# A change to a kernel

A Trainium2 kernel in Tile for eight cores. Each change is traced through the code before it is run; then its result is given, and at the end why.

## The inputs

From the reference program:

~~~python
D_MODEL = 2048
BATCH = 1
SEQ = 512
DEPTH = 1
CHUNK = 64
Q_BLOCK = 128
MIX_WIDTH = D_MODEL
HG_WIDTH = MIX_WIDTH // 2
SB_WIDTH = MIX_WIDTH - HG_WIDTH
HG_HEAD_DIM = 128
HG_HEADS = HG_WIDTH // HG_HEAD_DIM
SB_HEAD_DIM = 128
SB_HEADS = SB_WIDTH // SB_HEAD_DIM
D_FF = -(-(8 * D_MODEL) // (3 * 256)) * 256
IN_COLS = 4 * HG_WIDTH + 3 * SB_WIDTH
IN_SPLITS = (HG_WIDTH, 2 * HG_WIDTH, 3 * HG_WIDTH, 4 * HG_WIDTH,
             4 * HG_WIDTH + SB_WIDTH, 4 * HG_WIDTH + 2 * SB_WIDTH)
N_MOD = 6
EPS = 1e-6
TINY = 1e-30
kernel_name = "hymba_hgrn2_stickbreaking_adaln_trunk"
_drawn_inputs = setup_float32
def setup_float32(seed: int = 0) -> dict:
    key = jax.random.key(0)
    ks = jax.random.split(key, 16)
    f32 = jnp.float32
    def normal(k, shape, scale):
        return jax.random.normal(k, shape, f32) * scale
    def gain(k, shape):
        return 1.0 + 0.02 * jax.random.normal(k, shape, f32)
    return {
        'x': normal(ks[0], (BATCH, SEQ, D_MODEL), 1.0),
        'c': normal(ks[1], (BATCH, D_MODEL), 1.0),
        'norm1_g': gain(ks[2], (DEPTH, D_MODEL)),
        'w_in': normal(ks[3], (DEPTH, D_MODEL, IN_COLS), D_MODEL ** -0.5),
        'hg_lb_logits': normal(ks[4], (DEPTH, HG_WIDTH), 0.5),
        'hg_out_g': gain(ks[5], (DEPTH, HG_WIDTH)),
        'sb_q_g': gain(ks[6], (DEPTH, SB_HEAD_DIM)),
        'sb_k_g': gain(ks[7], (DEPTH, SB_HEAD_DIM)),
        'sb_out_g': gain(ks[8], (DEPTH, SB_WIDTH)),
        'w_out': normal(ks[9], (DEPTH, MIX_WIDTH, D_MODEL), MIX_WIDTH ** -0.5),
        'norm2_g': gain(ks[10], (DEPTH, D_MODEL)),
        'w_ffn_in': normal(ks[11], (DEPTH, D_MODEL, 2 * D_FF), D_MODEL ** -0.5),
        'w_ffn_out': normal(ks[12], (DEPTH, D_FF, D_MODEL), D_FF ** -0.5),
        'w_ada': normal(ks[13], (DEPTH, D_MODEL, N_MOD * D_MODEL), 0.5 * D_MODEL ** -0.5),
        'b_ada': normal(ks[14], (DEPTH, N_MOD * D_MODEL), 0.01),
    }
def setup_float32(seed=0):
    import zlib
    import numpy as np
    out = dict(_drawn_inputs(seed))
    spreads = {}
    factors = {'norm1_g': 8.0,
     'hg_out_g': 8.0,
     'sb_q_g': 8.0,
     'sb_k_g': 8.0,
     'sb_out_g': 8.0,
     'norm2_g': 8.0,
     'b_ada': 4.489}
    for name, (base, spread) in spreads.items():
        noise = np.random.default_rng([zlib.crc32(name.encode()), seed]).standard_normal(out[name].shape)
        drawn = base * np.exp(spread * noise) if base else spread * noise
        out[name] = jnp.asarray(drawn.astype(out[name].dtype))
    for name, factor in factors.items():
        out[name] = (out[name] * factor).astype(out[name].dtype)
    return out
def setup_inputs():
    return {k: jnp.asarray(v).astype(jnp.bfloat16) for k, v in setup_float32(0).items()}
~~~

## The kernel

This version passes the check below. Parts that the changes do not touch are left out, as marked.

~~~python
import numpy as np
import ml_dtypes
import concourse.bass as bass
import concourse.tile as tile
from concourse import mybir
BF = mybir.dt.bfloat16
F32 = mybir.dt.float32
U16 = mybir.dt.uint16
AF = mybir.ActivationFunctionType
OP = mybir.AluOpType
D = 2048
T = 512
FF = 5632
FFC = FF // 8
EPS = 1e-6
LN_TINY = -69.07755278982137
LEVELS = (128, 64, 32, 16, 8, 4, 2, 1)
SMALL = (16, 8, 4, 2, 1, 0)
SYNC = mybir.DependencyInfo(mybir.DependencyClass.Sync, mybir.DependencyReason.DATA)
GROUP = [list(range(8))]
def input_shard_spec():
    return {}
# ... lines 23 to 25 left out
    ident = (p == q).astype(np.float32)
# ... lines 27 to 39 left out
def kernel(tc, ins, outs):
    nc = tc.nc
    V, S, G, PE, SP = nc.vector, nc.scalar, nc.gpsimd, nc.tensor, nc.sync
# ... lines 43 to 47 left out
    with es:
        es.enter_context(tc.manual_schedule(engines={mybir.EngineType.PE, mybir.EngineType.SP}))
        P0 = es.enter_context(tc.sbuf_pool(name="p0", bufs=1))
        PA_cm = tc.sbuf_pool(name="pa", bufs=1)
        pa = PA_cm.__enter__()
        PM_cm = tc.sbuf_pool(name="pm", bufs=1)
        PM = PM_cm.__enter__()
        PS = es.enter_context(tc.psum_pool(name="ps", bufs=1))
        BUFS = {"mm": 3, "mx": 4, "acc": 1}
        def ps(shape, dt, tag, name):
            return PS.tile(shape, dt, tag=tag, bufs=BUFS[tag], name=name)
        def after(load, inst):
            tc.add_manual_dep(load.ins, inst.ins.name, SYNC, reason="keep the DMA engines free for the exchange")
        consts = P0.tile([128, 4 * 128 + 192], BF, name="consts")
        ident = consts[:, 0:128]
# ... lines 63 to 66 left out
        ones = P0.tile([128, 128], BF, name="ones")
        neg1 = P0.tile([128, 128], BF, name="neg1")
        onesf = P0.tile([8, 128], F32, name="onesf")
        eps = P0.tile([128, 1], F32, name="eps")
        identf = P0.tile([128, 128], F32, name="identf")
# ... lines 72 to 75 left out
        wout = P0.tile([128, 16, 256], BF, name="wout")
        every_o = P0.tile([128, 2, 8, 512], BF, name="every_o")
        every_x = P0.tile([128, 2, 8, 512], BF, name="every_x")
        every_mod = P0.tile([128, 8, 4], F32, name="every_mod")
        every_sh2 = P0.tile([128, 8, 2], BF, name="every_sh2")
        st_all = P0.tile([8, 2, 256], F32, name="st_all")
        vb = P0.tile([6, 256], BF, name="vb")
        n1rows = P0.tile([2, 128], BF, name="n1rows")
        vrows = P0.tile([6, 128], BF, name="vrows")
        VB = P0.tile([128, 14], F32, name="VB")
        VT = P0.tile([128, 6], F32, name="VT")
        modv = P0.tile([128, 12], F32, name="modv")
        A2 = P0.tile([128, 2], F32, name="A2")
        xoT = P0.tile([128, 2, T], BF, name="xoT")
        xo = P0.tile([128, 4, 256], BF, name="xo")
        g2bc = P0.tile([128, 256], F32, name="g2bc")
        csil = P0.tile([128, 16], BF, name="csil")
        crows = P0.tile([16, 128], BF, name="crows")
        SP.dma_start(out=crows[:], in_=ins["c"][0].rearrange("(a p) -> a p", p=128))
        S.dma_start(out=consts[:], in_=table[:, :])
        S.dma_start(out=vb[:], in_=ins["b_ada"][0].rearrange("(j x) -> j x", j=6)[:, bass.ds(pid * 256, 256)])
        S.dma_start(out=n1rows[:], in_=ins["norm1_g"][0, bass.ds(pid * 256, 256)].rearrange("(a p) -> a p", p=128))
        S.preload_act_table_set("natural_log_exp_and_others")
        cc_cm = tc.collective(
            replica_groups=GROUP,
            shared_outs=[every_mod[:], every_sh2[:], every_o[:], every_x[:], st_all[:]],
            sems=12)
        cc = cc_cm.__enter__()
        MOD, SH2, ST0, OO, XX = 0, 1, 2, 4, 8
        def gather(coll, dst, src, sem, pattern="R p f -> S p R f"):
            coll.remote_dma_broadcast_einops(dst, src, remote_sem=coll.sems[sem], repeat=pattern)
            coll.wait_inc(coll.sems[sem], 16, acquire=[dst])
        xt = [pa.tile([128, D], BF, tag="xt", bufs=4, name=f"xt{tb}") for tb in range(4)]
        w1 = pa.tile([128, 16, 7, 128], BF, name="w1")
        hT = pa.tile([128, 16, T], BF, name="hT")
        w_src = ins["w_in"][0].rearrange("(k p) c -> p k c", p=128)
        order = [1, 0, 5, 4, 2, 6, 3]
        ada_src = ins["w_ada"][0].rearrange("(k p) c -> p k c", p=128)
        ada = {}
        def load_ada(j, pool=pa, tag="ada", bufs=2):
            ada[j] = pool.tile([128, 16, 256], BF, tag=tag, bufs=bufs, name=f"ada{j}")
            return SP.dma_start(out=ada[j][:], in_=ada_src[:, :, bass.ds(pid * 256 + j * D, 256)])
        def load_w(c):
            return SP.dma_start(out=w1[:, :, c, :], in_=w_src[:, :, bass.ds(pid * 128 + order[c] * 1024, 128)])
        for tb in range(4):
            SP.dma_start(out=xt[tb][:], in_=ins["x"][0, tb * 128:(tb + 1) * 128, :])
        load_ada(1)
        load_ada(0)
        load_w(0)
        PTs = []
        for H in range(2):
            t = PM.tile([128, 2, 128], BF, name=f"PT{H}")
            G.memset(t[:], 0.0)
            PTs.append(t)
        pvc = ps([128, 16], BF, "acc", "pvc")
        PE.transpose(pvc[:], crows[:], ident[0:16, 0:16])
        cT = P0.tile([128, 16], F32, name="cT")
        V.tensor_copy(cT[:], pvc[:])
        ce = P0.tile([128, 16], F32, name="ce")
        S.activation(ce[:], cT[:], AF.Exp, scale=-1.0)
        V.tensor_scalar(ce[:], ce[:], 1.0, None, OP.add)
        V.reciprocal(ce[:], ce[:])
        V.tensor_tensor(csil[:], ce[:], cT[:], OP.mult)
        V.tensor_copy(identf[:], ident)
        pv = ps([128, 14], BF, "acc", "pv")
        for i in range(2):
            PE.transpose(pv[:, 6 * i:6 * i + 6], vb[:, i * 128:(i + 1) * 128], ident[0:6, 0:6])
        PE.transpose(pv[:, 12:14], n1rows[:], ident[0:2, 0:2])
        V.tensor_copy(VB[:], pv[:])
        n1g = VB[:, 12:14]
        b_of = lambda j: VB[:, 0:12].rearrange("p (i j) -> p j i", j=6)[:, j, :]
        n2g, hg_g, sb_g, sbk_g = VT[:, 0:2], VT[:, 2:3], VT[:, 3:4], VT[:, 5:6]
        sbq_g = P0.tile([128, 1], F32, name="sbq_g")
        def mod(j):
            pm = ps([128, 2], F32, "acc", f"pm{j}")
            for i in range(2):
                for k in range(16):
                    PE.matmul(pm[:, i:i + 1], lhsT=ada[j][:, k, i * 128:(i + 1) * 128], rhs=csil[:, k:k + 1],
                              start=k == 0, stop=k == 15)
            V.tensor_tensor(modv[:, 2 * j:2 * j + 2], pm[:], b_of(j), OP.add)
            return modv[:, 2 * j:2 * j + 2]
        junk = PM.tile([128, D], BF, name="junk")
        def x_stats(tb):
            ss = PM.tile([128, 1], F32, tag="ss", bufs=2, name=f"ss{tb}")
            if tb % 2 == 0:
                S.activation(junk[:], xt[tb][:], AF.Square, accum_out=ss[:])
            else:
                V.scalar_tensor_tensor(hT[:, 0:8, 256:512] if tb == 1 else hT[:, 8:16, 256:512],
                                       xt[tb][:].rearrange("p (a f) -> p a f", a=8), 1.0, xt[tb][:].rearrange("p (a f) -> p a f", a=8),
                                       OP.mult, OP.mult, accum_out=ss[:])
            r = PM.tile([128, 1], F32, tag="rs", bufs=2, name=f"r{tb}")
            S.activation(r[:], ss[:], AF.Ln, bias=eps[:], scale=1.0 / D)
            S.activation(r[:], r[:], AF.Exp, scale=-0.5)
            V.tensor_scalar(xt[tb][:], xt[tb][:], r[:], None, OP.mult)
        for H in range(2):
            x_stats(2 * H)
            x_stats(2 * H + 1)
            for kg in range(4):
                pt = ps([128, 4, 256], BF, "mx", f"pt{H}{kg}")
                for kk in range(4):
                    for tb in range(2):
                        PE.transpose(pt[:, kk, tb * 128:(tb + 1) * 128], xt[2 * H + tb][:, (kg * 4 + kk) * 128:(kg * 4 + kk + 1) * 128], ident)
                dst = hT[:, kg * 4:kg * 4 + 4, H * 256:(H + 1) * 256]
                if kg % 2 == 0:
                    S.activation(dst, pt[:], AF.Copy)
                else:
                    V.tensor_copy(dst, pt[:])
        send_mod = P0.tile([128, 4], F32, name="send_mod")
        sc1 = mod(1)
        V.scalar_tensor_tensor(send_mod[:, 0:2], sc1, 1.0, n1g, OP.add, OP.mult)
        sh1 = mod(0)
        sent = V.tensor_copy(send_mod[:, 2:4], sh1)
        gather(cc, every_mod[:], send_mod[:], MOD)
        after(load_w(1), sent)
        for c in range(2, 4):
            load_w(c)
        SP.dma_start(out=vrows[0:2, :], in_=ins["norm2_g"][0, bass.ds(pid * 256, 256)].rearrange("(a p) -> a p", p=128))
        SP.dma_start(out=vrows[2:3, :], in_=ins["hg_out_g"][0:1, bass.ds(pid * 128, 128)])
        SP.dma_start(out=vrows[3:4, :], in_=ins["sb_out_g"][0:1, bass.ds(pid * 128, 128)])
        SP.dma_start(out=vrows[4:5, :], in_=ins["sb_q_g"][0:1, :])
        SP.dma_start(out=vrows[5:6, :], in_=ins["sb_k_g"][0:1, :])
        for c in range(4, 7):
            load_w(c)
        SP.dma_start(out=wout[:], in_=ins["w_out"][0].rearrange("(k p) c -> p k c", p=128)[:, :, bass.ds(pid * 256, 256)])
        SP.dma_start(out=xo[:], in_=ins["x"][0].rearrange("(a p) c -> p a c", p=128)[:, :, bass.ds(pid * 256, 256)])
        load_ada(2)
        load_ada(4)
        for k in range(16):
            a1, s1 = every_mod[:, k // 2, (k % 2):(k % 2) + 1], every_mod[:, k // 2, 2 + (k % 2):3 + (k % 2)]
            if k % 3 == 1:
                S.activation(hT[:, k, :], hT[:, k, :], AF.Identity, bias=s1, scale=a1)
            else:
                V.tensor_scalar(hT[:, k, :], hT[:, k, :], a1, s1, OP.mult, OP.add)
        def proj(p, c, lo, hi, ks=range(16)):
            for k in ks:
                PE.matmul(p, lhsT=w1[:, k, c, :], rhs=hT[:, k, lo:hi], start=k == 0, stop=k == 15)
        st = {}
        def silu(dst, p, n, nm):
            a = PM.tile([128, n], F32, tag=f"sa{n}", bufs=1 if n == 512 else 2, name=f"sa{nm}")
            V.tensor_scalar(a[:], p[:], -1.0, 40.0, OP.mult, OP.min)
            S.activation(a[:], a[:], AF.Exp)
            S.activation(a[:], a[:], AF.Ln, bias=1.0)
            S.activation(a[:], a[:], AF.Exp, scale=-1.0)
            V.tensor_tensor(dst, p[:], a[:], OP.mult)
        pf = ps([128, T], F32, "mm", "pf")
        proj(pf[:], 0, 0, T)
        a = PM.tile([128, T], F32, name="fa")
# ... lines 223 to 225 left out
        mn = PM.tile([128, T], F32, name="mn")
        V.tensor_scalar(mn[:], pf[:], LN_TINY, 0.0, OP.max, OP.min)
        kx = PM.tile([128, T], F32, name="kx")
        V.tensor_scalar(kx[:], pf[:], -1.0, 0.0, OP.mult, OP.min)
        b = PM.tile([128, T], F32, name="b")
        for H in range(2):
# ... lines 232 to 234 left out
        kk = PM.tile([128, T], BF, name="kk")
        S.activation(kk[:], kx[:], AF.Exp)
        pq = ps([128, T], F32, "mm", "pq")
        proj(pq[:], 1, 0, T)
        qa = PM.tile([128, T], BF, name="qa")
        silu(qa[:], pq, T, "q")
        KQ = {}
        for lg in range(2):
            E = PM.tile([128, 4, T], BF, name=f"E{lg}")
            for l2 in range(2):
                Dl = pa.tile([128, 2, T], F32, tag="xt", bufs=4, name=f"D{lg}{l2}")
# ... lines 246 to 262 left out
        e = PM.tile([128, 256], BF, name="eA")
        S.activation(e[:], b[:, 0:256], AF.Exp, bias=b[:, 255:256], scale=-1.0)
        kA = PM.tile([128, 256], BF, name="kA")
        G.tensor_tensor(kA[:], e[:], kk[:, 0:256], OP.mult)
        e = PM.tile([128, 256], BF, name="eB")
        S.activation(e[:], b[:, 256:512], AF.Exp)
        qB = PM.tile([128, 256], BF, name="qB")
        G.tensor_tensor(qB[:], e[:], qa[:, 256:512], OP.mult)
        def hg_scores(H):
            o0 = H * 256
            sc = ps([128, 320], F32, "mx", f"sc{H}")
            PE.matmul(sc[:, 0:128], lhsT=KQ[0][:, o0:o0 + 128], rhs=KQ[0][:, o0 + 128:o0 + 256], start=True, stop=True)
            for bl in range(2):
                o = o0 + bl * 128
                PE.matmul(sc[0:64, 128 + bl * 64:192 + bl * 64], lhsT=KQ[1][:, o:o + 64], rhs=KQ[1][:, o + 64:o + 128], start=True, stop=True)
            for bl in range(2):
                for g in range(2):
                    o = o0 + bl * 128 + 64 * g
                    PE.matmul(sc[64 * g:64 * g + 32, 256 + bl * 32:288 + bl * 32], lhsT=KQ[2][:, o:o + 32],
                              rhs=KQ[2][:, o + 32:o + 64], start=True, stop=True)
            sm = ps([128, 6, 2, 32], F32, "mx", f"sm{H}")
            for li, h in enumerate(SMALL):
                for bl in range(2):
                    for g in range(4):
                        o = o0 + bl * 128 + g * 32
                        lh = KQ[3 + li][:, o:o + 32] if h else kk[:, o:o + 32]
                        rh = KQ[3 + li][:, o:o + 32] if h else qa[:, o:o + 32]
                        PE.matmul(sm[32 * g:32 * g + 32, li, bl, :], lhsT=lh, rhs=rh, start=True, stop=True, tile_position=(0, 32 * g))
            s128 = PM.tile([128, 128], BF, tag="s128", bufs=2, name=f"s128{H}")
            S.activation(s128[:], sc[:, 0:128], AF.Copy)
            PT = PTs[H]
            S.activation(PT[0:64, :, 64:128], sc[0:64, 128:256].rearrange("p (b t) -> p b t", b=2), AF.Copy)
            for g in range(2):
                S.activation(PT[64 * g:64 * g + 32, :, 64 * g + 32:64 * g + 64],
                             sc[64 * g:64 * g + 32, 256:320].rearrange("p (b t) -> p b t", b=2), AF.Copy)
            m = PM.tile([128, 6, 2, 32], BF, tag="m6", bufs=1, name=f"m6{H}")
            for bl in range(2):
                V.tensor_tensor(m[:, :, bl, :], sm[:, :, bl, :], lmask, OP.mult)
            V.tensor_tensor(m[:, 0:3], m[:, 0:3], m[:, 3:6], OP.add)
            V.tensor_tensor(m[:, 0], m[:, 0], m[:, 1], OP.add)
            for g in range(4):
                V.tensor_tensor(PT[32 * g:32 * g + 32, :, 32 * g:32 * g + 32], m[32 * g:32 * g + 32, 0], m[32 * g:32 * g + 32, 2], OP.add)
            st["s128", H] = s128
        def value(tb):
            pv2 = ps([128, 256], F32, "mm", f"pvv{tb}")
            for k in range(16):
                PE.matmul(pv2[:], lhsT=hT[:, k, tb * 128:(tb + 1) * 128], rhs=w1[:, k, 4:6, :], start=k == 0, stop=k == 15)
            v = PM.tile([128, 2, 128], BF, name=f"v{tb}")
            S.activation(v[:], pv2[:].rearrange("p (a d) -> p a d", a=2), AF.Copy)
            st["v", tb] = v
        def norm_sq(po, nm):
            sq = PM.tile([128, 256], BF, tag="hsq", bufs=2, name=f"hsq{nm}")
            S.activation(sq[:], po[:], AF.Square)
            return sq
        def norm_scale(sq, nm):
            pn = ps([128, 256], F32, "mx", f"pn{nm}")
            PE.matmul(pn[:], lhsT=ones[:], rhs=sq[:], start=True, stop=True)
            r = PM.tile([128, 256], F32, tag="hr", bufs=2, name=f"hr{nm}")
            S.activation(r[:], pn[:], AF.Ln, bias=eps[:], scale=1.0 / 128)
            S.activation(r[:], r[:], AF.Exp, scale=-0.5)
            return r
        oS = [PM.tile([128, 2, 256], BF, name=f"oS{H}") for H in range(2)]
        gates = {}
        def send_o(H, m):
            gather(cc, every_o[:, H, :, m * 256:(m + 1) * 256], oS[H][:, m, :], OO + 2 * H + m)
        def hg_carry():
            pc = ps([128, 2, 256], F32, "mx", "pc256")
            for bl in range(2):
                PE.matmul(pc[:, bl, :], lhsT=kA[:, bl * 128:(bl + 1) * 128], rhs=qB[:], start=True, stop=True)
            c256 = PM.tile([128, 2, 256], BF, name="c256")
            S.activation(c256[:], pc[:], AF.Copy)
            st["c256"] = c256
        def hg_av(H):
            po = ps([128, 256], F32, "acc", f"pohg{H}")
            if H == 1:
                for bl in range(2):
                    PE.matmul(po[:], lhsT=st["v", bl][:, 0, :], rhs=st["c256"][:, bl, :], start=bl == 0, stop=True, skip_group_check=True)
            for bl in range(2):
                PE.matmul(po[:, bl * 128:(bl + 1) * 128], lhsT=st["v", 2 * H + bl][:, 0, :], rhs=PTs[H][:, bl, :], start=H == 0, stop=True, skip_group_check=True)
            PE.matmul(po[:, 128:256], lhsT=st["v", 2 * H][:, 0, :], rhs=st["s128", H][:], start=False, stop=True, skip_group_check=True)
            st["hg", H] = po, norm_sq(po, f"hg{H}")
        def hg_out(H):
            po, sq = st["hg", H]
            t = PM.tile([128, 256], F32, tag="hgt", bufs=2, name=f"hgt{H}")
            V.scalar_tensor_tensor(t[:], po[:], hg_g, st["sg", H][:], OP.mult, OP.mult)
            r = norm_scale(sq, f"hg{H}")
            V.tensor_tensor(oS[H][:, 0, :], t[:], r[:], OP.mult)
            send_o(H, 0)
        def gate_g(H):
            pg = ps([128, 256], F32, "mm", f"pg{H}")
            proj(pg[:], 6, H * 256, H * 256 + 256)
            sg = PM.tile([128, 256], F32, name=f"sg{H}")
            silu(sg[:], pg, 256, f"g{H}")
            st["sg", H] = sg
        knT = PM.tile([128, T], BF, name="knT")
        qnT = PM.tile([128, T], BF, name="qnT")
        def kq_proj(H, a):
            if a == 0:
                st["pkq", H] = ps([128, 2, 256], F32, "mm", f"pkq{H}")
            p = st["pkq", H]
            proj(p[:, a, :], 2 + a, H * 256, H * 256 + 256)
            if a == 1:
                sq = PM.tile([128, 2, 256], BF, tag="kqs", bufs=1, name=f"kqs{H}")
                S.activation(sq[:], p[:], AF.Square)
                st["kqs", H] = sq
        def kq_norm(H):
            p = st["pkq", H]
            pn = ps([128, 2, 256], F32, "mx", f"pnkq{H}")
            PE.matmul(pn[:], lhsT=ones[:], rhs=st["kqs", H][:], start=True, stop=True)
            r = PM.tile([128, 2, 256], F32, tag="kqr", bufs=1, name=f"kqr{H}")
            S.activation(r[:], pn[:], AF.Ln, bias=eps[:], scale=1.0 / 128)
            S.activation(r[:], r[:], AF.Exp, scale=-0.5)
            for a, gain, dst in ((0, sbk_g, knT), (1, sbq_g[:], qnT)):
                V.scalar_tensor_tensor(dst[:, H * 256:(H + 1) * 256], p[:, a, :], gain, r[:, a, :], OP.mult, OP.mult)
        def sb_groups(H):
            blocks = [(kb, max(0, kb - 2 * H) * 128) for kb in range(2 * H + 2)]
            res = []
            for i in range(0, len(blocks), 2):
                off, grp = 0, []
                for kb, q0 in blocks[i:i + 2]:
                    grp.append((kb, q0, 256 - q0, off))
                    off += 256 - q0
                res.append((grp, off))
            return res
        def sb_z(H):
            info = []
            for gi, (grp, W) in enumerate(sb_groups(H)):
                pz = ps([128, 512], F32, "mx", f"pz{H}{gi}")
                for kb, q0, n, off in grp:
                    PE.matmul(pz[:, off:off + n], lhsT=knT[:, kb * 128:(kb + 1) * 128], rhs=qnT[:, H * 256 + q0:H * 256 + 256],
                              start=True, stop=True)
                zb = PM.tile([128, 512], BF, tag="zb", bufs=3, name=f"zb{H}{gi}")
                V.tensor_copy(zb[:, 0:W], pz[:, 0:W])
                ab = PM.tile([128, 512], BF, tag="ab", bufs=2, name=f"ab{H}{gi}")
                V.tensor_scalar(ab[:, 0:W].bitcast(U16), zb[:, 0:W].bitcast(U16), 0x7FFF, None, OP.bitwise_and)
                az = PM.tile([128, 512], F32, tag="az", bufs=1, name=f"az{H}{gi}")
                S.activation(az[:, 0:W], ab[:, 0:W], AF.Exp, scale=-1.0)
                L = PM.tile([128, 2, 512], BF, tag="L", bufs=3, name=f"L{H}{gi}")
                S.activation(L[:, 1, 0:W], az[:, 0:W], AF.Ln, bias=1.0)
                V.tensor_scalar(L[:, 0, 0:W], zb[:, 0:W], 0.0, None, OP.max)
                for kb, q0, n, o in grp:
                    if kb >= 2 * H:
                        V.tensor_tensor(L[:, :, o:o + 128], L[:, :, o:o + 128], strict.unsqueeze(1).to_broadcast([128, 2, 128]), OP.mult)
                info.append((zb, L))
            st["z", H] = info
        def sb_weights(H, gi):
            groups, info = sb_groups(H), st["z", H]
            flat = [(kb, q0, n, info[g][1], o) for g, (grp, _) in enumerate(groups) for kb, q0, n, o in grp]
            grp, W = groups[gi]
            zb, L = info[gi]
            px = ps([128, 512], F32, "mx", f"px{H}{gi}")
            for kb, q0, n, o in grp:
                sub = [(px[:, o:o + n], ident, zb[:, o:o + n])]
                if kb >= 2 * H:
                    sub.append((px[:, o:o + 128], ident, neg_mask))
                sub += [(px[:, o:o + n], neg_tri, L[:, a, o:o + n]) for a in range(2)]
                for kb2, q2, n2, L2, o2 in flat:
                    if kb2 > kb:
                        for a in range(2):
                            sub.append((px[:, o + q2 - q0:o + q2 - q0 + n2], neg1[:], L2[:, a, o2:o2 + n2]))
                for i, (d, l, r) in enumerate(sub):
                    PE.matmul(d, lhsT=l, rhs=r, start=i == 0, stop=True, skip_group_check=True)
            A = PM.tile([128, 512], BF, tag="A", bufs=2, name=f"A{H}{gi}")
            S.activation(A[:, 0:W], px[:, 0:W], AF.Exp)
            st["A", H, gi] = A
        def sb_av(H):
            po = ps([128, 256], F32, "mm", f"posb{H}")
            first = True
            groups = sb_groups(H)
            for gi in reversed(range(len(groups))):
                for kb, q0, n, o in groups[gi][0]:
                    PE.matmul(po[:, q0:256], lhsT=st["v", kb][:, 1, :], rhs=st["A", H, gi][:, o:o + n], start=first,
                              stop=True, skip_group_check=True)
                    first = False
            st["sb", H] = po, norm_sq(po, f"sb{H}")
        def sb_out(H):
            po, sq = st["sb", H]
            r = norm_scale(sq, f"sb{H}")
            gates["o", H] = V.scalar_tensor_tensor(oS[H][:, 1, :], po[:], sb_g, r[:], OP.mult, OP.mult)
            send_o(H, 1)
        kq_proj(0, 0)
        kq_proj(0, 1)
        kq_proj(1, 0)
        pvl = ps([128, 6], BF, "mx", "pvl")
        PE.transpose(pvl[:], vrows[:], ident[0:6, 0:6])
        V.tensor_copy(VT[:], pvl[:])
        V.tensor_scalar(sbq_g[:], VT[:, 4:5], 128.0 ** -0.5, None, OP.mult)
        kq_norm(0)
        kq_proj(1, 1)
        sb_z(0)
        value(0)
        kq_norm(1)
        value(1)
        hg_scores(0)
        sb_z(1)
        sb_weights(0, 0)
        gate_g(0)
        hg_scores(1)
        hg_av(0)
        sb_av(0)
        value(2)
        hg_out(0)
        sb_out(0)
        hg_carry()
        sb_weights(1, 1)
        value(3)
        sb_weights(1, 0)
        hg_av(1)
        gate_g(1)
        sb_av(1)
        pxo = ps([128, 2, T], BF, "mx", "pxo")
        for i in range(2):
            for tb in range(4):
                PE.transpose(pxo[:, i, tb * 128:(tb + 1) * 128], xo[:, tb, i * 128:(i + 1) * 128], ident)
        hg_out(1)
        sb_out(1)
        V.tensor_copy(xoT[:], pxo[:])
        mod(2)
        sc2 = mod(4)
        V.scalar_tensor_tensor(A2[:], sc2, 1.0, n2g, OP.add, OP.mult)
        PM_cm.__exit__(None, None, None)
        PA_cm.__exit__(None, None, None)
        PB = es.enter_context(tc.sbuf_pool(name="pb", bufs=1, reuse_waits="tile"))
        wgs = [PB.tile([128, 16, 2, n], BF, name=f"wg{lo}") for lo, n in ((0, 256), (256, 256))]
        wg2 = PB.tile([128, 16, 384], BF, name="wg512")
        x2T = PB.tile([128, 2, T], F32, name="x2T")
        x2tok = PB.tile([128, 4, 256], F32, name="x2tok")
        wo = PB.tile([128, 8, 5, 256], BF, name="wo")
        woh = PB.tile([128, 4, 256], BF, name="woh")
        act_all = PB.tile([128, 5, 8, T], BF, name="act_all")
        acth = PB.tile([128, 8, T], BF, name="acth")
        f_src = ins["w_ffn_in"][0].rearrange("(k p) c -> p k c", p=128)
        def load_wg(n, gu):
            lo = 256 * n
            return SP.dma_start(out=wgs[n][:, :, gu, :], in_=f_src[:, :, bass.ds(pid * FFC + gu * FF + lo, 256)])
        def load_wg2(at, src, n):
            return SP.dma_start(out=wg2[:, :, at:at + n], in_=f_src[:, :, bass.ds(pid * FFC + src, n)])
        after(load_wg(0, 0), gates["o", 0])
        after(load_wg(0, 1), gates["o", 1])
        def w_out(H):
            sl = slice(H * 256, (H + 1) * 256)
            x2g = PB.tile([128, 2, 256], BF, name=f"x2g{H}")
            sq = PB.tile([128, 2, 256], BF, name=f"x2sq{H}")
            st["x2sq", H] = sq
            for i in range(2):
                pw = ps([128, 256], F32, "mm", f"pw{H}{i}")
                n = 0
                for m in range(2):
                    for R in range(8):
                        PE.matmul(pw[:], lhsT=wout[:, m * 8 + R, i * 128:(i + 1) * 128], rhs=every_o[:, H, R, m * 256:(m + 1) * 256],
                                  start=n == 0, stop=n == 15)
                        n += 1
                V.scalar_tensor_tensor(x2T[:, i, sl], pw[:], modv[:, 4 + i:5 + i], xoT[:, i, sl], OP.mult, OP.add)
                gates["x", H] = V.tensor_scalar(x2g[:, i, :], x2T[:, i, sl], A2[:, i:i + 1], None, OP.mult)
                gather(cc, every_x[:, H, :, i * 256:(i + 1) * 256], x2g[:, i, :], XX + 2 * H + i)
                S.activation(sq[:, i, :], x2T[:, i, sl], AF.Square)
        def send_stats(H):
            pst = ps([1, 256], F32, "mx", f"pst{H}")
            for i in range(2):
                PE.matmul(pst[:], lhsT=ones[:, 0:1], rhs=st["x2sq", H][:, i, :], start=i == 0, stop=i == 1)
            stv = PB.tile([1, 256], F32, name=f"stv{H}")
            S.activation(stv[:], pst[:], AF.Copy)
            gather(cc, st_all[:, H, :], stv[:], ST0 + H, "R p f -> S (R p) f")
        def make_x2tok(tb):
            px2 = ps([128, 256], F32, "mx", f"px2{tb}")
            for i in range(2):
                PE.transpose(px2[:, i * 128:(i + 1) * 128], x2T[:, i, tb * 128:(tb + 1) * 128], identf[:])
            V.tensor_copy(x2tok[:, tb, :], px2[:])
        w_out(0)
        after(load_ada(3, PB, "adal", 1), gates["x", 0])
        make_x2tok(0)
        send_stats(0)
        make_x2tok(1)
        w_out(1)
        after(load_wg(1, 0), gates["x", 1])
        load_wg(1, 1)
        load_wg2(0, 512, 192)
# ... lines 540 to 542 left out
        for R in range(8):
            SP.dma_start(out=wo[:, R], in_=o_src[R, 0:640, bass.ds(pid * 256, 256)].rearrange("(i p) c -> p i c", p=128))
        h_src = ins["w_ffn_out"][0].rearrange("(b two f) c -> two f b c", two=2, f=FFC)
        for a2 in range(2):
            SP.dma_start(out=woh[64 * a2:64 * a2 + 64], in_=h_src[a2, 640:704, :, bass.ds(pid * 256, 256)])
        rbc = P0.tile([128, T], F32, name="rbc")
        def row_scale(H):
            prs = ps([128, 256], F32, "acc", f"prs{H}")
            PE.matmul(prs[:], lhsT=onesf[:], rhs=st_all[:, H, :], start=True, stop=True)
            r = rbc[:, H * 256:(H + 1) * 256]
            S.activation(r, prs[:], AF.Ln, bias=eps[:], scale=1.0 / D)
            S.activation(r, r, AF.Exp, scale=-0.5)
        bias = P0.tile([128, 12], F32, name="fbias")
        def ffn_w(i, g):
            if i >= 4:
                lo = 128 if i == 5 else 256 * g
                return lambda k: wg2[:, k, lo:lo + 128]
            wt, o = wgs[i // 2], (i % 2) * 128
            return lambda k: wt[:, k, g, o:o + 128]
        def ffn_bias(i):
            n = 2 if i < 5 else 1
            pb = ps([128, 2], F32, "acc", f"pb{i}")
            for g in range(n):
                w = ffn_w(i, g)
                for k in range(16):
                    PE.matmul(pb[:, g:g + 1], lhsT=w(k), rhs=every_sh2[:, k // 2, (k % 2):(k % 2) + 1], start=k == 0, stop=k == 15)
            V.tensor_copy(bias[:, 2 * i:2 * i + n], pb[:, 0:n])
        KO = [2 * r for r in range(8)] + [2 * r + 1 for r in range(8)]
        def ffn_half(p, i, g, H):
            w = ffn_w(i, g)
            for n, k in enumerate(KO):
                PE.matmul(p[:, H * 256:(H + 1) * 256], lhsT=w(k), rhs=every_x[:, H, k // 2, (k % 2) * 256:(k % 2) * 256 + 256],
                          start=n == 0, stop=n == 15)
        def ffn_full(i, g, tag):
            w = ffn_w(i, g)
            p = ps([128, T], F32, tag, f"pf{i}{g}")
            for n, k in enumerate(KO):
                PE.matmul(p[:].rearrange("p (a t) -> p a t", a=2), lhsT=w(k),
                          rhs=every_x[:, :, k // 2, (k % 2) * 256:(k % 2) * 256 + 256], start=n == 0, stop=n == 15)
            return p
        pfs = {}
        for i in range(2):
            for g in range(2):
                pfs[i, g] = ps([128, T], F32, "mm" if 2 * i + g < 3 else "mx", f"pf{i}{g}")
                ffn_half(pfs[i, g], i, g, 0)
                if (i, g) == (0, 0):
                    send_stats(1)
                if (i, g) == (0, 1):
                    row_scale(0)
                    make_x2tok(2)
                    make_x2tok(3)
        sh2 = mod(3)
        send_sh2 = P0.tile([128, 2], BF, name="send_sh2")
        V.tensor_copy(send_sh2[:], sh2)
        gather(cc, every_sh2[:], send_sh2[:], SH2)
        load_ada(5, PB, "adal", 1)
        row_scale(1)
        for i in range(2):
            for g in range(2):
                ffn_half(pfs[i, g], i, g, 1)
        every_out = every_o[:].rearrange("p a r f -> p (a r f)").rearrange("p (b r c) -> p b r c", b=4, r=8)
        cc_cm.__exit__(None, None, None)
        cc2 = es.enter_context(tc.collective(
            replica_groups=GROUP, shared_outs=[act_all[:], acth[:], every_o[:]], sems=11))
        def ffn_act(i, pgt, pup):
            M = 128 if i < 5 else 64
            g1t = PB.tile([M, T], F32, tag="g1t", bufs=2, name=f"g1t{i}")
            u1t = PB.tile([M, T], F32, tag="u1t", bufs=2, name=f"u1t{i}")
            at = PB.tile([M, T], BF, tag="at", bufs=3, name=f"at{i}")
            V.tensor_tensor(g1t[:], pgt, rbc[0:M, :], OP.mult)
            V.tensor_tensor(u1t[:], pup, rbc[128 - M:, :] if M == 64 else rbc[:], OP.mult)
            S.activation(g1t[:], g1t[:], AF.Silu, bias=bias[0:M, 2 * i:2 * i + 1])
            ub = bias[:, 2 * i + 1:2 * i + 2]
            if M == 64:
                V.tensor_copy(bias[0:64, 11:12], bias[64:128, 10:11])
                ub = bias[0:64, 11:12]
            V.scalar_tensor_tensor(at[:], u1t[:], ub, g1t[:], OP.add, OP.mult)
            gather(cc2, act_all[:, i] if i < 5 else acth[0:64], at[:], i)
        def late_g2():
            g2 = mod(5)
            pg2 = ps([128, 256], F32, "acc", "pg2")
            for i in range(2):
                PE.matmul(pg2[:, i * 128:(i + 1) * 128], lhsT=g2[:, i:i + 1].to_broadcast([128, 128]), rhs=identf[:], start=True, stop=True)
            V.tensor_copy(g2bc[:], pg2[:])
        ffn_bias(0)
        ffn_bias(1)
        for i in range(2):
            ffn_act(i, pfs[i, 0][:], pfs[i, 1][:])
        for i in (2, 3, 5, 4):
            tag = "mx" if i == 2 else "mm"
            ffn_bias(i)
            pgt = ffn_full(i, 0, tag)
            if i == 5:
                ffn_act(i, pgt[0:64], pgt[64:128])
                S.dma_start(out=acth[64:128].rearrange("p (b two) t -> p b two t", two=2)[:, :, 0, :],
                            in_=acth[0:64].rearrange("p (b two) t -> p b two t", two=2)[:, :, 1, :])
            else:
                pup = ffn_full(i, 1, tag)
                ffn_act(i, pgt[:], pup[:])
        late_g2()
        def ffn_out(py, tb, blocks, lo=0, hi=256):
            for i in blocks:
                for R in range(4 if i == 5 else 8):
                    lh = acth[:, 2 * R, tb * 128:(tb + 1) * 128] if i == 5 else act_all[:, i, R, tb * 128:(tb + 1) * 128]
                    rh = woh[:, R, lo:hi] if i == 5 else wo[:, R, i, lo:hi]
                    PE.matmul(py[:], lhsT=lh, rhs=rh, start=i == 0 and R == 0, stop=i == 4 and R == 7)
        def finish(py, tb, sem, lo=0, hi=256):
            t = PB.tile([128, hi - lo], F32, tag=f"yt{hi - lo}", bufs=2, name=f"yt{tb}{lo}")
            V.tensor_tensor(t[:], py[:], g2bc[:, lo:hi], OP.mult)
            y = PB.tile([128, hi - lo], BF, tag=f"y{hi - lo}", bufs=2, name=f"y{tb}{lo}")
            V.tensor_tensor(y[:], t[:], x2tok[:, tb, lo:hi], OP.add)
            gather(cc2, every_out[:, tb, :, lo:hi], y[:], sem)
            SP.dma_start(out=out[0, tb * 128:(tb + 1) * 128, :].rearrange("p (r c) -> p r c", r=8)[:, :, lo:hi],
                         in_=every_out[:, tb, :, lo:hi])
        pys = [ps([128, 256], F32, "mm", f"py{tb}") for tb in range(2)]
        with tc.manual_schedule(engines={mybir.EngineType.PE, mybir.EngineType.SP, mybir.EngineType.DVE}):
            for tb in range(2):
# ... lines 660 to 663 left out
            py = ps([128, 256], F32, "mm", "py2")
# ... lines 665 to 667 left out
                py = ps([128, 128], F32, "mm", f"py3{a2}")
# ... lines 669 to 671 left out
~~~

## The check

Each version is built for the chip and then run in the instruction-level simulator with its race detector on. The run must end, and the outputs must be finite and agree with the reference within bounds. A version can fail by a data race, a semaphore race, a deadlock, NaN or inf, wrong values, a read of memory that it has not written, or a refusal by the build. The simulator fills memory that was never written with NaN and refuses most reads of bytes that still belong to an earlier tile. Tile gives a tile its slot at its first write; tiles of one tag take their slots in the order in which the code first writes them, while other ready work may be reordered; a deadlock over slots is found when the kernel is built.

## Change 1, to the kernel above

~~~diff
--- before.py
+++ after.py
@@ -112,7 +112,7 @@
         order = [1, 0, 5, 4, 2, 6, 3]
         ada_src = ins["w_ada"][0].rearrange("(k p) c -> p k c", p=128)
         ada = {}
-        def load_ada(j, pool=pa, tag="ada", bufs=2):
+        def load_ada(j, pool=pa, tag="ada", bufs=3):
             ada[j] = pool.tile([128, 16, 256], BF, tag=tag, bufs=bufs, name=f"ada{j}")
             return SP.dma_start(out=ada[j][:], in_=ada_src[:, :, bass.ds(pid * 256 + j * D, 256)])
         def load_w(c):
@@ -146,46 +146,81 @@
         b_of = lambda j: VB[:, 0:12].rearrange("p (i j) -> p j i", j=6)[:, j, :]
         n2g, hg_g, sb_g, sbk_g = VT[:, 0:2], VT[:, 2:3], VT[:, 3:4], VT[:, 5:6]
         sbq_g = P0.tile([128, 1], F32, name="sbq_g")
-        def mod(j):
-            pm = ps([128, 2], F32, "acc", f"pm{j}")
+        def mod_steps(j, done=None):
+            pm = ps([128, 2], F32, "mx", f"pm{j}")
             for i in range(2):
                 for k in range(16):
                     PE.matmul(pm[:, i:i + 1], lhsT=ada[j][:, k, i * 128:(i + 1) * 128], rhs=csil[:, k:k + 1],
                               start=k == 0, stop=k == 15)
+                    yield
             V.tensor_tensor(modv[:, 2 * j:2 * j + 2], pm[:], b_of(j), OP.add)
+            if done:
+                done(modv[:, 2 * j:2 * j + 2])
+        def mod(j):
+            for _ in mod_steps(j):
+                pass
             return modv[:, 2 * j:2 * j + 2]
+        fillers = []
+        def fill(n=2):
+            for _ in range(n):
+                if not fillers:
+                    return
+                try:
+                    next(fillers[0])
+                except StopIteration:
+                    fillers.pop(0)
+        def flush():
+            while fillers:
+                fill()
         junk = PM.tile([128, D], BF, name="junk")
+        rs = {}
+        wrm = ps([128, 512], F32, "acc", "wrm")
+        def warm(n):
+            for _ in range(n):
+                PE.matmul(wrm[:], lhsT=ones[:], rhs=junk[:, 0:512], start=True, stop=True)
         def x_stats(tb):
-            ss = PM.tile([128, 1], F32, tag="ss", bufs=2, name=f"ss{tb}")
+            ss = PM.tile([128, 1], F32, tag="ss", bufs=4, name=f"ss{tb}")
             if tb % 2 == 0:
                 S.activation(junk[:], xt[tb][:], AF.Square, accum_out=ss[:])
             else:
                 V.scalar_tensor_tensor(hT[:, 0:8, 256:512] if tb == 1 else hT[:, 8:16, 256:512],
                                        xt[tb][:].rearrange("p (a f) -> p a f", a=8), 1.0, xt[tb][:].rearrange("p (a f) -> p a f", a=8),
                                        OP.mult, OP.mult, accum_out=ss[:])
-            r = PM.tile([128, 1], F32, tag="rs", bufs=2, name=f"r{tb}")
+            r = PM.tile([128, 1], F32, tag="rs", bufs=4, name=f"r{tb}")
             S.activation(r[:], ss[:], AF.Ln, bias=eps[:], scale=1.0 / D)
             S.activation(r[:], r[:], AF.Exp, scale=-0.5)
-            V.tensor_scalar(xt[tb][:], xt[tb][:], r[:], None, OP.mult)
-        for H in range(2):
-            x_stats(2 * H)
-            x_stats(2 * H + 1)
+            if tb % 2:
+                for t2 in (tb - 1, tb):
+                    V.tensor_scalar(xt[t2][:], xt[t2][:], rs[t2 % 2][:] if t2 < tb else r[:], None, OP.mult)
+            rs[tb % 2] = r
+        def transposes(H, kg):
+            pt = ps([128, 4, 256], BF, "mx", f"pt{H}{kg}")
+            for kk in range(4):
+                for tb in range(2):
+                    PE.transpose(pt[:, kk, tb * 128:(tb + 1) * 128], xt[2 * H + tb][:, (kg * 4 + kk) * 128:(kg * 4 + kk + 1) * 128], ident)
+            dst = hT[:, kg * 4:kg * 4 + 4, H * 256:(H + 1) * 256]
+            if kg % 2 == 0:
+                S.activation(dst, pt[:], AF.Copy)
+            else:
+                V.tensor_copy(dst, pt[:])
+        send_mod = P0.tile([128, 4], F32, name="send_mod")
+        with tc.manual_schedule(engines={mybir.EngineType.PE, mybir.EngineType.SP, mybir.EngineType.DVE}):
+            x_stats(0)
+            x_stats(1)
+            x_stats(2)
+            x_stats(3)
             for kg in range(4):
-                pt = ps([128, 4, 256], BF, "mx", f"pt{H}{kg}")
-                for kk in range(4):
-                    for tb in range(2):
-                        PE.transpose(pt[:, kk, tb * 128:(tb + 1) * 128], xt[2 * H + tb][:, (kg * 4 + kk) * 128:(kg * 4 + kk + 1) * 128], ident)
-                dst = hT[:, kg * 4:kg * 4 + 4, H * 256:(H + 1) * 256]
-                if kg % 2 == 0:
-                    S.activation(dst, pt[:], AF.Copy)
-                else:
-                    V.tensor_copy(dst, pt[:])
-        send_mod = P0.tile([128, 4], F32, name="send_mod")
-        sc1 = mod(1)
-        V.scalar_tensor_tensor(send_mod[:, 0:2], sc1, 1.0, n1g, OP.add, OP.mult)
-        sh1 = mod(0)
-        sent = V.tensor_copy(send_mod[:, 2:4], sh1)
+                transposes(0, kg)
+            sc1 = mod(1)
+            V.scalar_tensor_tensor(send_mod[:, 0:2], sc1, 1.0, n1g, OP.add, OP.mult)
+            transposes(1, 0)
+            transposes(1, 1)
+            sh1 = mod(0)
+            sent = V.tensor_copy(send_mod[:, 2:4], sh1)
+            transposes(1, 2)
+            transposes(1, 3)
         gather(cc, every_mod[:], send_mod[:], MOD)
+        warm(6)
         after(load_w(1), sent)
         for c in range(2, 4):
             load_w(c)
@@ -200,6 +235,7 @@
         SP.dma_start(out=xo[:], in_=ins["x"][0].rearrange("(a p) c -> p a c", p=128)[:, :, bass.ds(pid * 256, 256)])
         load_ada(2)
         load_ada(4)
+        load_ada(3)
         for k in range(16):
             a1, s1 = every_mod[:, k // 2, (k % 2):(k % 2) + 1], every_mod[:, k // 2, 2 + (k % 2):3 + (k % 2)]
             if k % 3 == 1:
@@ -209,6 +245,7 @@
         def proj(p, c, lo, hi, ks=range(16)):
             for k in ks:
                 PE.matmul(p, lhsT=w1[:, k, c, :], rhs=hT[:, k, lo:hi], start=k == 0, stop=k == 15)
+                fill()
         st = {}
         def silu(dst, p, n, nm):
             a = PM.tile([128, n], F32, tag=f"sa{n}", bufs=1 if n == 512 else 2, name=f"sa{nm}")
@@ -303,10 +340,13 @@
             for g in range(4):
                 V.tensor_tensor(PT[32 * g:32 * g + 32, :, 32 * g:32 * g + 32], m[32 * g:32 * g + 32, 0], m[32 * g:32 * g + 32, 2], OP.add)
             st["s128", H] = s128
-        def value(tb):
+        def value(tb, mid=None):
             pv2 = ps([128, 256], F32, "mm", f"pvv{tb}")
             for k in range(16):
                 PE.matmul(pv2[:], lhsT=hT[:, k, tb * 128:(tb + 1) * 128], rhs=w1[:, k, 4:6, :], start=k == 0, stop=k == 15)
+                fill()
+                if mid and k in mid:
+                    mid[k]()
             v = PM.tile([128, 2, 128], BF, name=f"v{tb}")
             S.activation(v[:], pv2[:].rearrange("p (a d) -> p a d", a=2), AF.Copy)
             st["v", tb] = v
@@ -452,23 +492,30 @@
         sb_z(0)
         value(0)
         kq_norm(1)
-        value(1)
+        gate_g(0)
         hg_scores(0)
         sb_z(1)
         sb_weights(0, 0)
-        gate_g(0)
+        value(1)
         hg_scores(1)
+        sb_av(0)
         hg_av(0)
-        sb_av(0)
-        value(2)
-        hg_out(0)
-        sb_out(0)
+        def set_A2(sc2):
+            V.scalar_tensor_tensor(A2[:], sc2, 1.0, n2g, OP.add, OP.mult)
+        def set_sh2(sh2):
+            send_sh2 = P0.tile([128, 2], BF, name="send_sh2")
+            V.tensor_copy(send_sh2[:], sh2)
+            gather(cc, every_sh2[:], send_sh2[:], SH2)
+        fillers.append(mod_steps(2))
+        value(2, {7: lambda: sb_out(0), 9: lambda: hg_out(0)})
+        fillers.append(mod_steps(4, set_A2))
+        gate_g(1)
+        sb_weights(1, 1)
         hg_carry()
-        sb_weights(1, 1)
+        fillers.append(mod_steps(3, set_sh2))
         value(3)
         sb_weights(1, 0)
         hg_av(1)
-        gate_g(1)
         sb_av(1)
         pxo = ps([128, 2, T], BF, "mx", "pxo")
         for i in range(2):
@@ -477,9 +524,7 @@
         hg_out(1)
         sb_out(1)
         V.tensor_copy(xoT[:], pxo[:])
-        mod(2)
-        sc2 = mod(4)
-        V.scalar_tensor_tensor(A2[:], sc2, 1.0, n2g, OP.add, OP.mult)
+        flush()
         PM_cm.__exit__(None, None, None)
         PA_cm.__exit__(None, None, None)
         PB = es.enter_context(tc.sbuf_pool(name="pb", bufs=1, reuse_waits="tile"))
@@ -499,41 +544,43 @@
             return SP.dma_start(out=wg2[:, :, at:at + n], in_=f_src[:, :, bass.ds(pid * FFC + src, n)])
         after(load_wg(0, 0), gates["o", 0])
         after(load_wg(0, 1), gates["o", 1])
-        def w_out(H):
+        def w_out(H, parts):
             sl = slice(H * 256, (H + 1) * 256)
-            x2g = PB.tile([128, 2, 256], BF, name=f"x2g{H}")
-            sq = PB.tile([128, 2, 256], BF, name=f"x2sq{H}")
-            st["x2sq", H] = sq
-            for i in range(2):
-                pw = ps([128, 256], F32, "mm", f"pw{H}{i}")
-                n = 0
-                for m in range(2):
-                    for R in range(8):
-                        PE.matmul(pw[:], lhsT=wout[:, m * 8 + R, i * 128:(i + 1) * 128], rhs=every_o[:, H, R, m * 256:(m + 1) * 256],
-                                  start=n == 0, stop=n == 15)
-                        n += 1
-                V.scalar_tensor_tensor(x2T[:, i, sl], pw[:], modv[:, 4 + i:5 + i], xoT[:, i, sl], OP.mult, OP.add)
-                gates["x", H] = V.tensor_scalar(x2g[:, i, :], x2T[:, i, sl], A2[:, i:i + 1], None, OP.mult)
-                gather(cc, every_x[:, H, :, i * 256:(i + 1) * 256], x2g[:, i, :], XX + 2 * H + i)
-                S.activation(sq[:, i, :], x2T[:, i, sl], AF.Square)
+            if 0 in parts:
+                st["x2g", H] = PB.tile([128, 2, 256], BF, name=f"x2g{H}")
+                st["x2sq", H] = PB.tile([128, 2, 256], BF, name=f"x2sq{H}")
+                st["pw", H] = [ps([128, 256], F32, "mm", f"pw{H}{i}") for i in range(2)]
+            for i, m in [(i, m) for i in range(2) for m in parts]:
+                pw = st["pw", H][i]
+                for R in range(8):
+                    PE.matmul(pw[:], lhsT=wout[:, m * 8 + R, i * 128:(i + 1) * 128], rhs=every_o[:, H, R, m * 256:(m + 1) * 256],
+                              start=m == 0 and R == 0, stop=m == 1 and R == 7)
+                    fill()
+                if m == 1:
+                    x2g, sq = st["x2g", H], st["x2sq", H]
+                    V.scalar_tensor_tensor(x2T[:, i, sl], pw[:], modv[:, 4 + i:5 + i], xoT[:, i, sl], OP.mult, OP.add)
+                    gates["x", H] = V.tensor_scalar(x2g[:, i, :], x2T[:, i, sl], A2[:, i:i + 1], None, OP.mult)
+                    gather(cc, every_x[:, H, :, i * 256:(i + 1) * 256], x2g[:, i, :], XX + 2 * H + i)
+                    S.activation(sq[:, i, :], x2T[:, i, sl], AF.Square)
         def send_stats(H):
             pst = ps([1, 256], F32, "mx", f"pst{H}")
             for i in range(2):
                 PE.matmul(pst[:], lhsT=ones[:, 0:1], rhs=st["x2sq", H][:, i, :], start=i == 0, stop=i == 1)
             stv = PB.tile([1, 256], F32, name=f"stv{H}")
-            S.activation(stv[:], pst[:], AF.Copy)
+            gates["st", H] = S.activation(stv[:], pst[:], AF.Copy)
             gather(cc, st_all[:, H, :], stv[:], ST0 + H, "R p f -> S (R p) f")
         def make_x2tok(tb):
             px2 = ps([128, 256], F32, "mx", f"px2{tb}")
             for i in range(2):
                 PE.transpose(px2[:, i * 128:(i + 1) * 128], x2T[:, i, tb * 128:(tb + 1) * 128], identf[:])
             V.tensor_copy(x2tok[:, tb, :], px2[:])
-        w_out(0)
-        after(load_ada(3, PB, "adal", 1), gates["x", 0])
+        w_out(0, (0, 1))
+        w_out(1, (0,))
         make_x2tok(0)
         send_stats(0)
         make_x2tok(1)
-        w_out(1)
+        flush()
+        w_out(1, (1,))
         after(load_wg(1, 0), gates["x", 1])
         load_wg(1, 1)
         load_wg2(0, 512, 192)
@@ -559,26 +606,29 @@
                 return lambda k: wg2[:, k, lo:lo + 128]
             wt, o = wgs[i // 2], (i % 2) * 128
             return lambda k: wt[:, k, g, o:o + 128]
-        def ffn_bias(i):
+        def bias_steps(i):
             n = 2 if i < 5 else 1
             pb = ps([128, 2], F32, "acc", f"pb{i}")
             for g in range(n):
                 w = ffn_w(i, g)
                 for k in range(16):
                     PE.matmul(pb[:, g:g + 1], lhsT=w(k), rhs=every_sh2[:, k // 2, (k % 2):(k % 2) + 1], start=k == 0, stop=k == 15)
+                    yield
             V.tensor_copy(bias[:, 2 * i:2 * i + n], pb[:, 0:n])
         KO = [2 * r for r in range(8)] + [2 * r + 1 for r in range(8)]
-        def ffn_half(p, i, g, H):
+        def ffn_half(p, i, g, H, nf=1):
             w = ffn_w(i, g)
             for n, k in enumerate(KO):
                 PE.matmul(p[:, H * 256:(H + 1) * 256], lhsT=w(k), rhs=every_x[:, H, k // 2, (k % 2) * 256:(k % 2) * 256 + 256],
                           start=n == 0, stop=n == 15)
+                fill(nf)
         def ffn_full(i, g, tag):
             w = ffn_w(i, g)
             p = ps([128, T], F32, tag, f"pf{i}{g}")
             for n, k in enumerate(KO):
                 PE.matmul(p[:].rearrange("p (a t) -> p a t", a=2), lhsT=w(k),
                           rhs=every_x[:, :, k // 2, (k % 2) * 256:(k % 2) * 256 + 256], start=n == 0, stop=n == 15)
+                fill()
             return p
         pfs = {}
         for i in range(2):
@@ -591,15 +641,15 @@
                     row_scale(0)
                     make_x2tok(2)
                     make_x2tok(3)
-        sh2 = mod(3)
-        send_sh2 = P0.tile([128, 2], BF, name="send_sh2")
-        V.tensor_copy(send_sh2[:], sh2)
-        gather(cc, every_sh2[:], send_sh2[:], SH2)
         load_ada(5, PB, "adal", 1)
-        row_scale(1)
         for i in range(2):
+            fillers.append(bias_steps(i))
             for g in range(2):
                 ffn_half(pfs[i, g], i, g, 1)
+            if i == 0:
+                flush()
+                row_scale(1)
+        flush()
         every_out = every_o[:].rearrange("p a r f -> p (a r f)").rearrange("p (b r c) -> p b r c", b=4, r=8)
         cc_cm.__exit__(None, None, None)
         cc2 = es.enter_context(tc.collective(
@@ -618,28 +668,27 @@
                 ub = bias[0:64, 11:12]
             V.scalar_tensor_tensor(at[:], u1t[:], ub, g1t[:], OP.add, OP.mult)
             gather(cc2, act_all[:, i] if i < 5 else acth[0:64], at[:], i)
-        def late_g2():
-            g2 = mod(5)
+        def late_g2(g2):
             pg2 = ps([128, 256], F32, "acc", "pg2")
             for i in range(2):
                 PE.matmul(pg2[:, i * 128:(i + 1) * 128], lhsT=g2[:, i:i + 1].to_broadcast([128, 128]), rhs=identf[:], start=True, stop=True)
             V.tensor_copy(g2bc[:], pg2[:])
-        ffn_bias(0)
-        ffn_bias(1)
         for i in range(2):
             ffn_act(i, pfs[i, 0][:], pfs[i, 1][:])
         for i in (2, 3, 5, 4):
             tag = "mx" if i == 2 else "mm"
-            ffn_bias(i)
+            fillers.append(bias_steps(i))
             pgt = ffn_full(i, 0, tag)
             if i == 5:
+                flush()
+                fillers.append(mod_steps(5, late_g2))
                 ffn_act(i, pgt[0:64], pgt[64:128])
                 S.dma_start(out=acth[64:128].rearrange("p (b two) t -> p b two t", two=2)[:, :, 0, :],
                             in_=acth[0:64].rearrange("p (b two) t -> p b two t", two=2)[:, :, 1, :])
             else:
                 pup = ffn_full(i, 1, tag)
+                flush()
                 ffn_act(i, pgt[:], pup[:])
-        late_g2()
         def ffn_out(py, tb, blocks, lo=0, hi=256):
             for i in blocks:
                 for R in range(4 if i == 5 else 8):
~~~

### Trace

1. Hunks in order.
 - `load_ada` default `bufs=3`: pool `pa` grows by 8192 bytes per partition.
 - `mod` becomes the generator `mod_steps`, with `pm` moved from tag "acc" to "mx"; `fill` and `flush` are new.
 - `wrm` (tag "acc") and `warm` are new. `ss` and `rs` get four buffers, scaling is paired, and `transposes` is split out under a manual schedule that includes DVE.
 - `load_ada(3)` moves to the "ada" tag; `proj` and `value` call `fill`, and `value` gains `mid`.
 - The attention sequence is reordered, with mod 2, 4 and 3 as fillers.
 - `w_out` takes parts, and `pw` tiles live across calls.
 - `bias_steps`, `row_scale(1)` and `late_g2` are rearranged on tag "acc".

2. SBUF space. `pa`: xt 4×4096 = 16384, w1 28672, hT 16384, ada 3×8192 = 24576, total 86016 bytes. Printed `P0` tiles sum to about 55100. Printed `PM` tiles, without KQ, sum to about 63744. Total about 204860 against about 212800 usable. Partly left out: the lines that fill KQ. Eight separate KQ tiles of 1024 bytes would bring the sum to about 213050, just over. However, `E{lg}` is an untagged [128, 4, T] pair holding 2×4 = 8 levels, exactly the eight KQ entries, which suggests KQ is slices of E. The total cannot be formed fully; a small risk stays.

3. ada slots. SP writes ada1, ada0, ada2, ada4, ada3. The first three take the three slots, ada4 needs ada1 (read by `mod(1)`), and ada3 needs ada0 (read by `mod(0)`). Both readers are earlier in PE order and depend on no later SP load, so SP cannot block the cycle shut. ada3 is loaded before `mod_steps(3)` reads it, and all reads end at `flush()` before `PA_cm.__exit__`.

4. x_stats. tb=0 sets `rs[0]=r0`. tb=1 scales xt0 by r0 and xt1 by its own r, then sets `rs[1]`. tb=2 sets `rs[0]=r2`; tb=3 scales xt2 by r2 and xt3 by r3. Four slots keep all alive. The scratch output of tb=3, `hT[:, 8:16, 256:512]`, is overwritten by `transposes(1, 2)` and `(1, 3)`, a tracked write-after-write. Values are as before.

5. Manual DVE order. DVE: square 1, scale 0 and 1, square 3, scale 2 and 3, copies (0,1) and (0,3), mod 1 add, send_mod, copy (1,1), mod 0 add, `sent`, copy (1,3). PE follows the same order, so no DVE instruction waits for a PE instruction stuck behind it. mx tiles: pt00 to pt03, pm1, pt10, pt11, pm0, pt12, pt13; each is evacuated before or as the fourth later tile needs room. No cycle.

6. `warm(6)` reads `ones` and `junk[:, 0:512]`. Who wrote junk? `S.activation(junk[:], ...)` for tb 0 and 2. The operands are BF, and the output [128, 512] F32 is exactly one bank. `wrm` is first written after pvc and pv, both copied out by V; it is not read and is released after its last matmul. pohg0 is the next acc tile, so it does not wait on anything later.

7. Filler counts. `value(2)`: 16 trips × 2 = 32 steps, all of mod 2's matmuls. `gate_g(1)`: the first step runs mod 2's add, then 31 steps of mod 4. `value(3)`: step 1 is the last matmul of mod 4, step 2 its add and `set_A2`, and 30 steps go to mod 3. Nothing fills until `flush()`, which does the last two matmuls, the add and `set_sh2`. modv 4:6, A2 and send_sh2 are thus written before `w_out`. n2g comes from VT, written much earlier.

8. Does pm3 held open lock tag "mx"? After pm3 come px10, pxo, pnhg1 and pnsb1: four more tiles over four slots, and pm3 is released only after `flush`, behind pnsb1 on PE. A strict ring would place pnsb1 on pm3's slot and deadlock. Slots come from a pool of free ones, though: px10 is freed by `S.activation(A...)`, pnhg1 by its Ln. At pnsb1 only pm3 and pxo need remain held. So a free slot exists, and this is the sharpest point of the version rather than a failure.

9. Other mx pressure. During `value(2)`: pm2, pnsb0 (k=7), pnhg0 (k=9), and the scores released earlier by S and V. pm4 spans px11 and pc256, each evacuated by S. Every count stays at four or below.

10. mm. Sequence pf, pq, pkq0, pkq1, pvv0, pg0, pvv1, posb0, pvv2, pg1, pvv3, posb1. `kq_norm(1)` precedes pg0, so pkq1 is released. At pvv2, posb0 is held until `sb_out(0)` at k=7 inside the same loop; pg0 and pvv1 are freed by silu and the copy, so pvv2 has a slot. Then pw00, pw01, pw10, pw11: pw11 takes a slot that pw00 leaves after V reads it. Later pf00, pf01, pf10 take three.

11. Moved reads. `sb_av(0)` and `hg_av(0)` read v0 and v1; `value(1)` is before both. `hg_out(0)` reads sg0 from `gate_g(0)`. `hg_av(1)` reads c256, v2, v3 and s128 of H=1, all earlier. A takes A00, A11, A10 over two slots; A10 needs A00, whose reader `sb_av(0)` is earlier. Clean.

12. Accumulation. Interleaved groups sit in separate banks: pm, pvv, pw and pb each own a tile. The Trainium skill's PSUM page says `first_mm` clears the bits of its own 2 KiB bank in the written quadrants, so an open group elsewhere is unharmed. Inside pm, column 0's group ends before column 1's starts. For pw, `start=m == 0 and R == 0` fires once per tile, including the H=1 tiles paused between calls.

13. Exchange. `w_out(1, (0,))` waits for H=1, m=0, sent by `hg_out(1)` earlier on every core. SH2 keeps semaphore index 1, used once, and `acquire=[dst]` precedes `bias_steps(0)`. Semaphore indices are unchanged, so no wait gains a second source.

14. acc with one slot in the FFN. Generator 0 gets 16+16 steps of one, then `flush` copies pb0 before `row_scale(1)` writes prs1. pb1 follows after prs1's Ln. For i=5 the fills inside `ffn_full` finish pb5 before the read of `bias[64:128, 10:11]`. For i=4 the fillers are mod 5, then bias 4: 32 steps finish pm5's matmuls, then `late_g2` writes pg2 and copies it before pb4 is first written. The acc order never needs a later release.

15. Weighing. The riskiest new access is pm3 left open in tag "mx" across pxo and two norm tiles, closed by the evacuation of px10 in `S.activation(A[:, 0:W], px[:, 0:W], AF.Exp)`. The second risk is space through unseen KQ lines. No certain fault appears in the printed lines; the forecast is that the version passes.

Verdict before the run: it passes the check (chance of passing: 77 in 100).

### Result

The version passed the check.

## Why change 1 passed

A near version deadlocked:

~~~text
concourse.bass_interp.DeadlockException: Deadlock detected!
Tile pw11_1168 (needed by I-1194, InstMatmult from kernel.py::555) is waiting for a slot of tag 'mm' of pool 'ps' (bufs=3); all of that tag's slots are held by pw00_1121, pw01_1122, pw10_1167.
If the tiles on a line above must be live at the same time, raise bufs= for their tag or give some of them another tag.
Core 0, ins I-1104, BassTilePoolBoundary (release boundary of pool pa) from kernel.py::528 deadlocked waiting for instruction I-1202, InstMatmult from kernel.py::153 to complete in instruction I-1104
[cut]
~~~

From that version to this one:

~~~diff
--- before.py
+++ after.py
@@ -513,4 +513,5 @@
         sb_weights(1, 1)
         hg_carry()
+        fillers.append(mod_steps(3, set_sh2))
         value(3)
         sb_weights(1, 0)
@@ -575,5 +576,4 @@
             V.tensor_copy(x2tok[:, tb, :], px2[:])
         w_out(0, (0, 1))
-        fillers.append(mod_steps(3, set_sh2))
         w_out(1, (0,))
         make_x2tok(0)
~~~

The easiest place to break is the hand-over from pool `pa` to pool `PB`. The rule comes from the message: the release boundary of `pa` waits for the instructions that use its tiles, and `ada[3]` is one of them.

In the near version `fillers.append(mod_steps(3, set_sh2))` stood after `w_out(0, (0, 1))`, so the `flush()` before `PA_cm.__exit__` left mod 3 unissued. Its matmuls came out of `fill()` inside `w_out(1, (0,))`. The message shows I-1104, the release boundary of pool `pa`, waiting for matmul I-1202. It also shows `pw11`, needed by matmul I-1194, waiting for a "mm" slot held by pw00, pw01 and pw10.

The link between the two is cut from the message. Likely, pw00 is freed only after `V.scalar_tensor_tensor(x2T[...], pw[:], ...)`, whose output is a `PB` tile that needs `pa`'s bytes. PE is manually scheduled, so I-1202 stays behind I-1194, and the cycle closes.

Here the append precedes `value(3)`. Thirty of mod 3's 32 matmuls issue there, and `flush()` issues the last two before the exits. The boundary then needs no PE instruction behind the `pw` tiles, so pw00 drains and pw11 gets its slot.

On a chip. No chip run of this version is shown, and a pass in the simulator leaves that open.

The trace in hindsight. The forecast was right. The deciding close is in step 3: "all reads end at `flush()` before `PA_cm.__exit__`". The counts of step 7 support it: 31 steps of mod 4 in `gate_g(1)`, 30 of mod 3 in `value(3)`, and two matmuls left for `flush()`.

Step 10 has pw11 taking pw00's slot "after V reads it", but does not follow that instruction's write into `x2T`, a `PB` tile. The near version's cycle most likely closes there. Step 15 names pm3 in tag "mx" as the riskiest access instead.

Step 2 rested partly on left-out lines, with KQ guessed to be slices of E. The pass settles that the space suffices. It also settles step 8's doubt about a slot for pnsb1.

To carry over. When deferred matmuls on a manually scheduled PE read a tile of a pool that is being closed, check that the last of them issues before the exit. Otherwise check that no earlier PE instruction needs a PSUM slot whose reader writes into the pool that takes over the space.
